# A change to a kernel

A Trainium2 kernel in Tile. Each change is traced through the code before it is run; then its result is given, and at the end why.

## The inputs

From the reference program:

~~~python
D_MODEL = 1024
BATCH = 1
SEQ = 1024
DEPTH = 1
HEAD_DIM = 64
DIL_PAIRS = ((128, 1), (512, 4), (2048, 16))
N_DIL_GROUPS = len(DIL_PAIRS)
HEADS_PER_DIL_GROUP = 4
N_DIL_HEADS = N_DIL_GROUPS * HEADS_PER_DIL_GROUP
DIL_WIDTH = N_DIL_HEADS * HEAD_DIM
DIL_OUT_WIDTH = HEADS_PER_DIL_GROUP * HEAD_DIM
N_FOX_HEADS = 8
FOX_WIDTH = N_FOX_HEADS * HEAD_DIM
FOX_BLOCK = 128
N_BRANCHES = 2
D_FF = -(-8 * D_MODEL // (3 * 256)) * 256
RMS_EPS = 1e-6
NEG_INF = -1e30
ATTN_SCALE = HEAD_DIM ** -0.5
IN_COLS = 3 * DIL_WIDTH + 3 * FOX_WIDTH + N_FOX_HEADS + N_BRANCHES * D_MODEL
kernel_name = 'hybrid_dilated_fox_gated_block'
_drawn_inputs = setup_inputs
def setup_inputs(seed: int = 0) -> dict:
    key = jax.random.key(seed)
    ks = jax.random.split(key, 13)
    f32 = jnp.float32
    def dense(k, shape, fan_in, gain=1.0):
        return jax.random.normal(k, shape, f32) * (gain * fan_in ** -0.5)
    return {
        'x': jax.random.normal(ks[0], (BATCH, SEQ, D_MODEL), f32),
        'norm_mix_g': 1.0 + 0.01 * jax.random.normal(ks[1], (DEPTH, D_MODEL), f32),
        'w_in': dense(ks[2], (DEPTH, D_MODEL, IN_COLS), D_MODEL),
        'b_fgt': jax.random.uniform(ks[3], (DEPTH, N_FOX_HEADS), f32, 1.0, 4.0),
        'b_gate': 0.01 * jax.random.normal(ks[4], (DEPTH, N_BRANCHES * D_MODEL), f32),
        'w_dil_out': dense(ks[5], (DEPTH, DIL_OUT_WIDTH, D_MODEL), DIL_OUT_WIDTH),
        'w_fox_out': dense(ks[6], (DEPTH, FOX_WIDTH, D_MODEL), FOX_WIDTH),
        'w_out': dense(ks[7], (DEPTH, D_MODEL, D_MODEL), D_MODEL),
        'norm_ffn_g': 1.0 + 0.01 * jax.random.normal(ks[8], (DEPTH, D_MODEL), f32),
        'w_ffn_in': dense(ks[9], (DEPTH, D_MODEL, 2 * D_FF), D_MODEL),
        'w_ffn_down': dense(ks[10], (DEPTH, D_FF, D_MODEL), D_FF),
        'norm_final_g': 1.0 + 0.01 * jax.random.normal(ks[11], (D_MODEL,), f32),
    }
def setup_inputs(seed=0):
    import zlib
    import numpy as np
    out = dict(_drawn_inputs(seed))
    spreads = {}
    factors = {'norm_mix_g': 8.0, 'b_gate': 30.178, 'norm_ffn_g': 34.111, 'norm_final_g': 31.996}
    for name, (base, spread) in spreads.items():
        noise = np.random.default_rng([zlib.crc32(name.encode()), seed]).standard_normal(out[name].shape)
        drawn = base * np.exp(spread * noise) if base else spread * noise
        out[name] = __import__('jax').numpy.asarray(drawn.astype(out[name].dtype))
    for name, factor in factors.items():
        out[name] = (out[name] * factor).astype(out[name].dtype)
    return out
~~~

## The kernel

This version passes the check below. Parts that the changes do not touch are left out, as marked.

~~~python
from contextlib import ExitStack
import concourse.bass as bass
import concourse.tile as tile
from concourse import bass_isa, mybir
from concourse.masks import make_identity
from concourse._compat import with_exitstack
F32 = mybir.dt.float32
F32R = mybir.dt.float32r
I32 = mybir.dt.int32
AF = mybir.ActivationFunctionType
ALU = mybir.AluOpType
PSUM = bass.MemoryType.PSUM
P = 128
D = 1024
S = 1024
KT = D // P
NT = S // P
HALF = 512
DH = 64
SCALE = DH ** -0.5
EPS = 1e-6
DIL_W = 768
FOX_W = 512
FOX0 = 3 * DIL_W
# ... lines 25 to 28 left out
NEG = -1e30
BIG = 1e33
SLOPES = [2.0 ** (-8.0 * k / 12.0) for k in range(1, 13)]
class Pair:
    def __init__(self, hi, lo):
        self.hi, self.lo = hi, lo
    def __getitem__(self, idx):
        return Pair(self.hi[idx], self.lo[idx])
# ... lines 37 to 53 left out
):
# ... lines 55 to 57 left out
    def pool_of(name, bufs, side="left"):
        return tc.tile_pool(name=name, bufs=bufs, side=side, reuse_waits="tile")
    wpool = ctx.enter_context(tc.tile_pool(name="wpool", bufs=2))
    cpool = ctx.enter_context(tc.tile_pool(name="cpool", bufs=1))
    small = ctx.enter_context(tc.tile_pool(name="small", bufs=4))
    right = ctx.enter_context(tc.tile_pool(name="right", bufs=1, side="right")).tile([P, 88], F32, name="right")
# ... lines 64 to 68 left out
    dpool = ctx.enter_context(tc.tile_pool(name="dpool", bufs=1, space=bass.MemoryType.DRAM))
    o_dram = dpool.tile([6, P, S], F32, name="o_dram")
    uid = [0]
    def nm(s):
        uid[0] += 1
        return f"{s}_{uid[0]}"
    def pd():
        return psd.tile([P, HALF], F32, tag="d", name=nm("pd"))
    def split(hi, lo, src):
        nc.scalar.activation(out=hi, in_=src, func=AF.Copy)
        return nc.vector.tensor_tensor(out=lo, in0=src, in1=hi.bitcast(F32), op=ALU.subtract)
    def mm3(psum, w, m, start, stop):
        nc.tensor.matmul(psum, w.hi, m.hi, start=start, stop=False)
        nc.tensor.matmul(psum, w.hi, m.lo, start=False, stop=False)
        last_mm[0] = nc.tensor.matmul(psum, w.lo, m.hi, start=False, stop=stop)
    last_mm = [None]
    last_w = [None]
    def load_w(src, kt, n, tag="w", bufs=2, pool=None, chunk=None, rpool=None, rbufs=2, shared=0, between=None):
        pool = pool or wpool
        row = -(-n // P) * P
        hi = pool.tile([P, kt, row], F32R, tag=tag + "h", name=nm("wh"), bufs=bufs)
        lo = pool.tile([P, kt, row], F32R, tag=tag + "l", name=nm("wl"), bufs=bufs)
        chunk = chunk or n
        for c0 in range(0, n, chunk):
            cs = slice(c0, min(n, c0 + chunk))
            own = rpool and c0 >= shared
            raw = (rpool if own else wpool).tile([P, kt, cs.stop - c0], F32, tag="wr", name=nm("wr"),
                                                 bufs=rbufs if own else 2)
# ... lines 97 to 104 left out
    ones = cpool.tile([P, P], F32, name="ones")
# ... lines 106 to 130 left out
    def norm_transpose(xt, gain, hT, col, pool, by_sqrt, bufs=2):
# ... lines 132 to 137 left out
        for k0 in range(0, KT, 4):
# ... lines 139 to 162 left out
    hT_all = Pair(hT_t[:, 0], hT_t[:, 1])
    hT = [hT_all[:, :, hh * HALF:(hh + 1) * HALF] for hh in range(2)]
    g_dram = dpool.tile([2 * KT, P, S], F32, name="g_dram")
    fqk_dram = dpool.tile([2, 4, 2, P, S], F32, name="fqk_dram")
    vf_dram = dpool.tile([NT, P, FOX_W], F32, name="vf_dram")
    dqk_dram = dpool.tile([2, 3, 2, P, S], F32, name="dqk_dram")
    vd_dram = dpool.tile([3, NT, P, 256], F32, name="vd_dram")
    STR = ((1, 4, 8), (1, 8, 8))
# ... lines 171 to 175 left out
    def ahead(pool, c0, dst, dl=1, sc=1.0):
# ... lines 177 to 182 left out
        for hh in range(2):
            st = pool.tile([P, dl, n], F32, tag="fst", name=nm("fst"), bufs=2)
            nc.scalar.activation(out=st[:], in_=view(pf[hh][:], dl), func=AF.Copy, scale=sc)
            nc.scalar.dma_start(out=residues(dst, dl, hh), in_=st[:])
    def dil_cols(u, g, a):
        return a * DIL_W + g * 256 + u * P
    TWOS = [[(0, g, a) for g in range(2)] for a in range(2)] + [[(0, 2, a), (1, 0, a)] for a in range(2)]
    TWOS.append([(1, g, 0) for g in (1, 2)])
    BESIDE = [(1, g, 1) for g in (1, 2)]
    B11, B21 = hT[0][:, :4], hT[0][:, 4:]
    B12, B22 = hT[1][:, :4], hT[1][:, 4:]
    def raw_w(src):
        t = wpool.tile([P, KT, P], F32, tag="wr", name=nm("wr"), bufs=2)
# ... lines 196 to 201 left out
    def left_side(pool, rg, ru, bufs):
        def pair(k, tag, bufs):
            return Pair(*[pool.tile([P, k, P], F32R, tag=tag + n, name=nm("w" + n), bufs=bufs) for n in "hl"])
        def fill(w, raw):
# ... lines 206 to 223 left out
    def projections(pool, T, c, dst, dls, sc, hl=False):
        T1, T2, T3, T4 = T
        def put(i, hh, op):
            st = pool.tile([P, dls[i], HALF // dls[i]], F32, tag="qo", name=nm("qo"), bufs=4)
            op(st[:], dls[i])
            if hl:
                flat = st[:].rearrange("p r i -> p (r i)")
                hi = pool.tile([P, HALF], F32R, tag="qh", name=nm("qh"), bufs=2)
                split(hi[:], flat, flat)
                d = dst[i][:, :, hh * HALF:(hh + 1) * HALF]
                nc.scalar.dma_start(out=d[0], in_=hi[:].bitcast(F32))
                nc.gpsimd.dma_start(out=d[1], in_=flat)
            else:
                nc.gpsimd.dma_start(out=residues(dst[i], dls[i], hh), in_=st[:])
        cc, v2, v3 = [pool.tile([P, HALF], F32, tag=n, name=nm(n), bufs=1) for n in ("cc", "v2", "v3")]
        A1, S12, S34, A22 = left_side(pool, *[raw_w(w_in[:, c0:c0 + P]) for c0 in c], 1)
        b1, b2, b3 = pd(), pd(), pd()
        def copy(out, bank, r=1):
            nc.scalar.activation(out=out, in_=view(bank[:], r), func=AF.Copy, scale=sc)
        def join(out, bank, other, r=1):
            p, q = view(bank[:], r), view(other[:], r)
            if sc == 1.0:
                nc.vector.tensor_tensor(out=out, in0=p, in1=q, op=ALU.add)
            else:
                nc.vector.scalar_tensor_tensor(out=out, in0=p, scalar=sc, in1=q, op0=ALU.mult, op1=ALU.add)
        flat = view(cc[:], 1), view(v2[:], 1), view(v3[:], 1)
        prod(b1, A1[:, :4], B11, True)
        copy(flat[0], b1)
        prod(b2, S12[:, 4:], T2, True)
        join(flat[1], b2, cc)
        prod(b1, A1[:, 4:], B21)
        put(0, 0, lambda o, r: copy(o, b1, r))
        prod(b2, S34[:, :4], T3)
        join(flat[2], b2, cc)
        prod(b3, S12[:, :4], T1, True)
        put(1, 1, lambda o, r: join(o, b3, v3, r))
        prod(b2, A22, T4)
        put(1, 0, lambda o, r: join(o, b2, cc, r))
        prod(b3, S34[:, 4:], B22)
        put(0, 1, lambda o, r: join(o, b3, v2, r))
# ... lines 264 to 267 left out
    half = [slice(0, 64), slice(64, 128)]
    def finish(pool, po, den, o):
        dn = pool.tile([P, HALF], F32, tag="den", name=nm("den"), bufs=1)
# ... lines 271 to 273 left out
        nc.vector.tensor_tensor(out=dn[:], in0=den[:], in1=rn[:], op=ALU.mult)
        nc.vector.scalar_tensor_tensor(out=dn[:], in0=dn[:], scalar=2.0, in1=rn[:],
                                       op0=ALU.subtract, op1=ALU.mult)
        nc.vector.scalar_tensor_tensor(out=o, in0=po[:], scalar=-1.0, in1=dn[:],
                                       op0=ALU.mult, op1=ALU.mult)
    def turns(ops):
        done = []
        for two in zip(*ops[::-1]):
            for o, a, b in two:
# ... lines 283 to 286 left out
                else:
                    with tc.issue_after(done[0].ins), tc.issue_after(done[1].ins):
                        mm()
    lf = cpool.tile([P, NT, 8], F32, name="lf")
    negc = cpool.tile([P, NT, 8], F32, name="negc")
    w0_ctx = pool_of("w0", 1, side="right")
    w0pool = w0_ctx.__enter__()
    def load_wv(w, cols):
        for c0, n, at in cols:
            raw = wpool.tile([P, KT, n], F32, tag="wr" if n == P else "wf", name=nm("wr"), bufs=2 if n == P else 1)
            nc.sync.dma_start(out=raw[:], in_=w_in[:, c0:c0 + n].rearrange("(k p) c -> p k c", p=P))
            last = split(w.hi[:, :, at:at + n], w.lo[:, :, at:at + n], raw[:])
        return last
    with pool_of("foxv", 2) as vpool:
        xts = []
        def load_x():
            i = len(xts)
            if i < NT:
                xts.append(vpool.tile([P, D], F32, tag="xt", name=nm("xt"), bufs=4))
                nc.sync.dma_start(out=xts[i][:], in_=x[i * P:(i + 1) * P, :])
        load_x()
        gain1 = load_gain(vpool, norm_mix_g)
        nc.gpsimd.memset(ones[:], 1.0)
        bg = cpool.tile([P, 16], F32, name="bg")
        bf = cpool.tile([P, 8], F32, name="bf")
        nc.gpsimd.dma_start(out=bf[0:1, :], in_=b_fgt[0:1, :])
        with nc.allow_non_contiguous_dma("per-partition gate bias"):
            nc.gpsimd.dma_start(out=bg[:], in_=b_gate[0].rearrange("(k p) -> p k", p=P))
        nc.gpsimd.partition_broadcast(bf[:], bf[0:1, :])
        wv = load_w(w_in[:, FOX0 + 2 * FOX_W:FGT0], KT, FOX_W, tag="wv", bufs=1, pool=vpool,
                    chunk=P, rpool=vpool, rbufs=3, shared=2 * P, between=load_x)
        def values(i):
            hh, c = divmod(i * P, HALF)
            st = vpool.tile([P, FOX_W], F32, tag="vst", name=nm("vst"), bufs=2)
            n = 256 if i < 2 else FOX_W
            for c0 in range(0, FOX_W, n):
                pv = pd()
                for k in range(KT):
                    mm3(pv[:, :n], hT[hh][:, k, c:c + P], wv[:, k, c0:c0 + n], k == 0, k == KT - 1)
                nc.vector.tensor_copy(st[:, c0:c0 + n], pv[:, :n])
            nc.gpsimd.dma_start(out=vf_dram[i], in_=st[:])
        for i in range(NT):
            load_x()
            hh, c = divmod(i * P, HALF)
            norm_transpose(xts[i][:], gain1, hT[hh], c, vpool, False)
            if i == NT - 3:
                w0 = Pair(*[w0pool.tile([P, KT, 264], F32R, name=nm("w0"), bufs=1) for _ in range(2)])
                load_wv(w0, [(2 * DIL_W, 128, 0), (2 * DIL_W + 128, 128, 128), (FGT0, 8, 256)])
# ... lines 335 to 479 stand in the diff
                pt = pd()
                kj = kx[e][:, j * P:(j + 1) * P]
                nc.tensor.matmul(pt[:, HALF - n:], kj, qx[e][:, qs], start=True, stop=False)
                nc.tensor.matmul(pt[:, HALF - n:], kj, ql[e][:, qs], start=False, stop=True)
                Lj = L[:, off[j]:off[j + 1]]
                c0 = HALF - width[j]
                nc.scalar.activation(out=Lj, in_=pt[:, c0:], func=AF.Identity,
                                     bias=negc[:, j, h:h + 1])
                if j >= 4 * b:
                    nc.gpsimd.affine_select(out=Lj[:, :P], in_=Lj[:, :P], compare_op=ALU.is_ge,
                                            fill=NEG, base=0, pattern=[[1, P]], channel_multiplier=-1)
                if j == 0:
                    if b == 0:
                        nc.vector.tensor_copy(Mx[:, :P], Lj[:, :P])
# ... lines 494 to 500 stand in the diff
            nj = 4 * b + 4
            runs = [(j, j + 2) for j in range(0, 4 * b, 2)] + [(j, j + 1) for j in range(4 * b, nj)]
            for j0, j1 in runs:
                Lr = L[:, off[j0]:off[j1]]
                n = j1 - j0
                c0 = HALF - width[j0]
                if n == 1:
                    nc.vector.tensor_tensor(out=Lr, in0=Lr, in1=Mx[:, c0:], op=ALU.subtract)
# ... lines 509 to 515 stand in the diff
                c0 = HALF - width[j]
                if j == 1 and c0:
                    nc.vector.tensor_copy(Mx[:, :c0], L[:, :c0])
                prev = L[:, c0:HALF] if j == 1 else Mx[:, c0:]
                nc.vector.tensor_tensor(out=Mx[:, c0:], in0=prev, in1=L[:, off[j]:off[j + 1]], op=ALU.add)
        def fox_values(pool, scs, pr, b):
            nj = 4 * b + 4
            for sc in scs:
                fox_exp(sc, b)
            po, den = pd(), pd()
# ... lines 526 to 550 stand in the diff
        for u, g, a in BESIDE:
            ahead(fpool, dil_cols(u, g, a), dqk_dram[u, g, a], STR[a][g], (SCALE, 1.0)[a])
        vd, last_pv = [None, None, None], [None]
# ... lines 554 to 570 stand in the diff
                pts = [pd(), pd()]
                ms = [P if j < NT - 1 else 64 for j in range(4 * jj, 4 * jj + 4)]
                turns([[(pts[e][:, i * P:i * P + m], rows(0, 1, e)[:, 0, j * P:(j + 1) * P],
                         rows(0, 0, e)[:, 0, j * P + b:j * P + 2 * m:2])
                        for i, (j, m) in enumerate(zip(range(4 * jj, NT), ms))] for e in range(2)])
                for e in range(2):
                    for a, m, w in ((0, 4, P),) if jj == 0 else ((0, 3, P), (3, 1, 64)):
                        nc.vector.scalar_tensor_tensor(
                            out=L0[e][:, 4 * jj + a:4 * jj + a + m, :w], scalar=-SLOPES[2 * u + e],
                            in0=R0[:, b:2 * w:2].unsqueeze(1).broadcast_to([P, m, w]),
                            in1=pts[e][:, a * P:a * P + m * w].rearrange("p (a c) -> p a c", a=m),
                            op0=ALU.mult, op1=ALU.add)
            pts = [pd(), pd()]
            turns([[(pts[e][:, i * P:(i + 1) * P], rows(2, 1, e)[:, b + 2 * i], rows(2, 0, e)[:, b + 2 * i])
                    for i in range(4)] for e in range(2)])
            for e in range(2):
                nc.vector.scalar_tensor_tensor(
                    out=L2[e][:], in0=R2[:].unsqueeze(1).broadcast_to([P, 4, P]), scalar=-SLOPES[8 + 2 * u + e],
                    in1=pts[e][:].rearrange("p (a c) -> p a c", a=4), op0=ALU.mult, op1=ALU.add)
            for r2 in range(2):
                r = b + 2 * r2
                pts = [pd(), pd()]
                turns([[(pts[e][:, kb * 256:kb * 256 + 256], rows(1, 1, e)[:, r + 4 * kb], rows(1, 0, e)[:, r])
                        for kb in range(2)] for e in range(2)])
                for e in range(2):
                    nc.vector.scalar_tensor_tensor(
                        out=L1[e][:, r2], in0=R1[:], scalar=-4.0 * SLOPES[4 + 2 * u + e],
                        in1=pts[e][:].rearrange("p (k i) -> p k i", k=2), op0=ALU.mult, op1=ALU.add)
# ... lines 599 to 609 stand in the diff
            nc.vector.tensor_copy(M0[:, 0], L0[:, 0, :64])
            nc.vector.tensor_tensor(out=M0[:, 1:], in0=L0[:, 1:, :64], in1=L0[:, :NT - 1, 64:], op=op)
            nc.vector.tensor_tensor(out=M2, in0=M2, in1=L2[:], op=op)
            for kb in range(2):
                nc.vector.tensor_tensor(out=M1, in0=M1, in1=L1[:, :, kb], op=op)
        def dil_exp(sc):
            L0, L1, L2, Mx = sc
            M0, M1, M2 = by_query(Mx)
            nc.vector.tensor_tensor(out=L0[:, :, :64], in0=L0[:, :, :64], in1=M0, op=ALU.subtract)
            nc.vector.tensor_tensor(out=L0[:, :NT - 1, 64:], in0=L0[:, :NT - 1, 64:], in1=M0[:, 1:],
                                    op=ALU.subtract)
            nc.scalar.activation(out=L0[:, :NT - 1], in_=L0[:, :NT - 1], func=AF.Exp)
            nc.scalar.activation(out=L0[:, NT - 1, :64], in_=L0[:, NT - 1, :64], func=AF.Exp)
            nc.vector.tensor_tensor(out=L2[:], in0=L2[:], in1=M2, op=ALU.subtract)
            nc.scalar.activation(out=L2[:], in_=L2[:], func=AF.Exp)
            for kb in range(2):
                nc.vector.tensor_tensor(out=L1[:, :, kb], in0=L1[:, :, kb], in1=M1, op=ALU.subtract)
            nc.scalar.activation(out=L1[:], in_=L1[:], func=AF.Exp)
            over_keys(sc, ALU.add)
        def dil_values(pool, scs, u, b):
            for sc in scs:
                dil_exp(sc)
            po, den = pd(), pd()
            todo = []
            for e in (1, 0):
                L0, L1, L2, _ = scs[e]
                p0, p1, p2 = po[half[e], :], *[po[half[e], :].rearrange(*v, **n) for *v, n in (
                    ("p (i r) -> p r i", dict(r=2)), ("p (m c) -> p c m", dict(c=4)))]
                one = [(p1[:, r2], 1, b + 2 * r2 + 4 * kb, L1[:, r2, kb]) for r2 in range(2) for kb in range(2)]
                one += [(p2[:, c2], 2, b + 2 * c2, L2[:, c2]) for c2 in range(4)]
                for j in range(NT):
                    m = P if j < NT - 1 else 64
                    one.append((p0[:, j * 64:j * 64 + m], 0, j, L0[:, j, :m]))
                todo.append(one)
            n = len(todo[0])
            for i in range(n):
                for e, one in zip((1, 0), todo):
                    dst, g, tt, src = one[i]
# ... lines 648 to 672 stand in the diff
                    ring["L1"] += [ov2[:, i * S:(i + 1) * S].rearrange("p (a b c) -> p a b c", a=2, b=2)
                                   for i in range(2)]
                if pend:
# ... lines 676 to 681 stand in the diff
            ahead(fpool, GATE0 + n * P, g_dram[n])
    with pool_of("gates", 2) as mpool:
        def land():
            return mpool.tile([P, S], F32, tag="land", name=nm("land"), bufs=4)
        ohl = {}
        def load_o(br, c0, n):
            o = Pair(mpool.tile([P, n, S], F32R, name=nm("oh"), bufs=1),
                     mpool.tile([P, n, S], F32R, name=nm("ol"), bufs=1))
            for c in range(n):
                raw = land()
                nc.gpsimd.dma_start(out=raw[:], in_=o_dram[c0 + c])
                if br == 0:
                    split(*[t[:, c].rearrange("p (i b) -> p b i", b=2) for t in (o.hi, o.lo)],
                          raw[:].rearrange("p (b i) -> p b i", b=2))
                else:
                    split(o.hi[:, c], o.lo[:, c], raw[:])
            ohl[br] = o
        def merge(br, dt):
            gt = land()
            nc.sync.dma_start(out=gt[:], in_=g_dram[br * KT + dt])
            nc.scalar.activation(out=gt[:], in_=gt[:], func=AF.Sigmoid,
                                 bias=bg[:, br * 8 + dt:br * 8 + dt + 1])
            if br == 1:
                ms[dt] = mpool.tile([P, S], F32, tag="m", name=nm("m"), bufs=LAG + 2)
            def evac(hh, pt):
                hs = slice(hh * HALF, (hh + 1) * HALF)
                m, g = ms[dt][:, hs], gt[:, hs]
                if br == 1:
                    nc.vector.tensor_tensor(out=m, in0=pt[:], in1=g, op=ALU.mult)
                else:
                    nc.vector.tensor_tensor(out=g, in0=pt[:], in1=g, op=ALU.mult)
                    nc.vector.tensor_tensor(out=m, in0=m, in1=g, op=ALU.add)
                    split(hT[hh].hi[:, dt], hT[hh].lo[:, dt], m)
            wsrc, kt = ((w_dil_out, 2), (w_fox_out, 4))[br]
            w = load_w(wsrc[:, dt * P:(dt + 1) * P], kt, P)
# ... lines 717 to 719 left out
        for n, (br, dt) in enumerate(merge_order):
# ... lines 721 to 723 left out
    f_ctx.__exit__(None, None, None)
    x1_dram = dpool.tile([NT, P, D], F32, name="x1_dram")
    x_ctx = pool_of("xpool", 1, side="right")
    x1 = x_ctx.__enter__().tile([P, NT, D], F32, name="x1")
    with pool_of("wout", 2) as mpool:
        gain2 = load_gain(mpool, norm_ffn_g)
        for c0 in range(0, D, HALF):
            ws = []
            for hh in range(2):
                pts = [pd() for _ in range(4)]
                def mms(t, k):
                    mm3(pts[t][:], hT[hh][:, k, t * P:(t + 1) * P], ws[k // 2][:, k % 2], k == 0, k == KT - 1)
                def take(t):
                    xs = x1[:, 4 * hh + t, c0:c0 + HALF]
                    nc.vector.tensor_tensor(out=xs, in0=pts[t][:], in1=xs, op=ALU.add)
                    if c0 > 0:
                        nc.scalar.dma_start(out=x1_dram[4 * hh + t], in_=x1[:, 4 * hh + t, :])
                        norm_transpose(x1[:, 4 * hh + t, :], gain2, hT[hh], t * P, mpool, True, 4)
                if hh == 0:
                    for k in range(KT):
                        if k % 2 == 0:
                            src = w_out[k * P:(k + 2) * P, c0:c0 + HALF]
# ... lines 746 to 762 left out
    t_ctx = pool_of("comb", 1)
    tT = t_ctx.__enter__().tile([P, 2, 3, 4, HALF], F32R, name="tT")
    T2, T3, T4 = [Pair(tT[:, 0, i], tT[:, 1, i]) for i in range(3)]
    T1 = B12
# ... lines 767 to 770 left out
    f1 = k_ctx.__enter__().tile([P, 4, HALF], F32, name="f1")
    with pool_of("first", 2) as fpool:
# ... lines 773 to 790 left out
        f2, f3, f4 = [fpool.tile([P, 4, HALF], F32, name=nm("f"), bufs=1) for _ in range(3)]
        def vec(out, p, q, op=ALU.subtract):
            nc.vector.tensor_tensor(out=out[:], in0=p[:], in1=q[:], op=op)
        def back(out, b):
            vec(out, b.hi.bitcast(F32), b.lo.bitcast(F32), ALU.add)
# ... lines 796 to 810 left out
    with pool_of("up", 1) as fpool:
        def tmp(n):
            return fpool.tile([P, HALF], F32, tag=n, name=nm(n), bufs=1)
# ... lines 814 to 844 left out
    groups, at = [], 0
# ... lines 846 to 848 left out
    with pool_of("down", 1) as fpool:
        acc = fpool.tile([P, NT, D], F32, name="acc", bufs=1)
        for gi, grp in enumerate(groups):
            last = gi == len(groups) - 1
# ... lines 853 to 911 left out
    for i, (shape, dtype) in enumerate(_OUTS):
# ... lines 913 to 919 left out
~~~

## The check

Each version is built for the chip and then run in the instruction-level simulator with its race detector on. The run must end, and the outputs must be finite and agree with the reference within bounds. A version can fail by a data race, a semaphore race, a deadlock, NaN or inf, wrong values, a read of memory that it has not written, or a refusal by the build. The simulator fills memory that was never written with NaN and refuses most reads of bytes that still belong to an earlier tile. Tile gives a tile its slot at its first write; tiles of one tag take their slots in the order in which the code first writes them, while other ready work may be reordered; a deadlock over slots is found when the kernel is built.

## Change 1, to the kernel above

~~~diff
--- before.py
+++ after.py
@@ -335,145 +335,150 @@
             if i > 0:
                 values(i - 1)
         values(NT - 1)
-    with pool_of("comb1", 1) as tpool:
-        T3, T2, T1, T4 = [Pair(t[:, 0], t[:, 1]) for t in (
-            tpool.tile([P, 2, 4, HALF], F32R, name=nm("tT")) for _ in range(4))]
-        T = T1, T2, T3, T4
-        def form(k0):
-            ks = slice(k0, k0 + 2)
-            f1, f2, f3, f4 = [wpool.tile([P, 2, HALF], F32, tag=t, name=nm("f"), bufs=2)
-                              for t in ("wh", "wh", "wl", "wl")]
-            def vec(out, p, q, op=ALU.subtract):
-                nc.vector.tensor_tensor(out=out[:], in0=p[:], in1=q[:], op=op)
-            def back(out, b):
-                vec(out, b.hi[:, ks].bitcast(F32), b.lo[:, ks].bitcast(F32), ALU.add)
-            def keep(t, f):
-                split(t.hi[:, ks], t.lo[:, ks], f[:])
-            back(f3, B11)
-            back(f2, B12)
-            back(f4, B22)
-            vec(f1, f2, f3)
-            keep(T1, f1)
-            vec(f2, f4, f2)
-            keep(T3, f2)
-            vec(f4, f4, f1)
-            keep(T2, f4)
-            back(f3, B21)
-            vec(f3, f3, f4)
-            keep(T4, f3)
-        with pool_of("dilv", 1) as vpool:
-            sts = [vpool.tile([P, 512], F32, name=nm("vst"), bufs=1) for _ in range(2)]
-            w12 = Pair(*[vpool.tile([P, KT, 512], F32R, name=nm("wv"), bufs=1) for _ in range(2)])
-            last = load_wv(w12, [(2 * DIL_W + 256 + i * P, P, i * P) for i in range(4)])
-            for g0, w, n in ((0, w0, 264), (1, w12, 512)):
-                for tt in range(NT):
-                    pv = pd()
-                    for k in range(KT):
-                        st = hT_all[:, k, tt * P:(tt + 1) * P] if g0 == 0 else hT_all[:, k, tt::8]
-                        mm3(pv[:, :n], st, w[:, k, :n], k == 0, k == KT - 1)
-                    st = sts[tt % 2]
-                    m = n // 256 * 256
-                    nc.scalar.activation(out=st[:, :m], in_=pv[:, :m], func=AF.Copy)
-                    if g0 == 0:
-                        nc.vector.tensor_tensor(out=lf[:, tt, :], in0=pv[:, 256:264], in1=bf[:], op=ALU.add)
-                        nc.scalar.dma_start(out=vd_dram[0, tt], in_=st[:, :m])
-                    else:
-                        nc.scalar.dma_start(out=vd_dram[1:3, tt].rearrange("g p c -> p g c"),
-                                            in_=st[:].rearrange("p (g c) -> p g c", g=2))
-            with tc.issue_after(last.ins):
-                form(0)
-                form(2)
-        w0_ctx.__exit__(None, None, None)
-        def decay(sums, az, u, t1, tot):
-            nc.gpsimd.memset(sums[:], 1.0)
-            nc.gpsimd.affine_select(out=sums[:, 0], in_=sums[:, 0], compare_op=ALU.is_ge, fill=0.0, base=0,
+    t_ctx = pool_of("comb1", 1)
+    tpool = t_ctx.__enter__()
+    def place(n, name, dtype=F32R):
+        return tpool.tile([P, 2 * S], dtype, tag=f"T{n}", name=name, bufs=1)
+    T = [Pair(*[place(2 * n + i, nm("tT"))[:].rearrange("p (k c) -> p k c", k=4) for i in range(2)]) for n in range(4)]
+    T1, T2, T3, T4 = T
+    def form(k0):
+        ks = slice(k0, k0 + 2)
+        f1, f2, f3, f4 = [wpool.tile([P, 2, HALF], F32, tag=t, name=nm("f"), bufs=2)
+                          for t in ("wh", "wh", "wl", "wl")]
+        def vec(out, p, q, op=ALU.subtract):
+            nc.vector.tensor_tensor(out=out[:], in0=p[:], in1=q[:], op=op)
+        def back(out, b):
+            vec(out, b.hi[:, ks].bitcast(F32), b.lo[:, ks].bitcast(F32), ALU.add)
+        def keep(t, f):
+            split(t.hi[:, ks], t.lo[:, ks], f[:])
+        back(f3, B11)
+        back(f2, B12)
+        back(f4, B22)
+        vec(f1, f2, f3)
+        keep(T1, f1)
+        vec(f2, f4, f2)
+        keep(T3, f2)
+        vec(f4, f4, f1)
+        keep(T2, f4)
+        back(f3, B21)
+        vec(f3, f3, f4)
+        keep(T4, f3)
+    with pool_of("dilv", 1) as vpool:
+        sts = [vpool.tile([P, 512], F32, name=nm("vst"), bufs=1) for _ in range(2)]
+        w12 = Pair(*[vpool.tile([P, KT, 512], F32R, name=nm("wv"), bufs=1) for _ in range(2)])
+        last = load_wv(w12, [(2 * DIL_W + 256 + i * P, P, i * P) for i in range(4)])
+        for g0, w, n in ((0, w0, 264), (1, w12, 512)):
+            for tt in range(NT):
+                pv = pd()
+                for k in range(KT):
+                    st = hT_all[:, k, tt * P:(tt + 1) * P] if g0 == 0 else hT_all[:, k, tt::8]
+                    mm3(pv[:, :n], st, w[:, k, :n], k == 0, k == KT - 1)
+                st = sts[tt % 2]
+                m = n // 256 * 256
+                nc.scalar.activation(out=st[:, :m], in_=pv[:, :m], func=AF.Copy)
+                if g0 == 0:
+                    nc.vector.tensor_tensor(out=lf[:, tt, :], in0=pv[:, 256:264], in1=bf[:], op=ALU.add)
+                    nc.scalar.dma_start(out=vd_dram[0, tt], in_=st[:, :m])
+                else:
+                    nc.scalar.dma_start(out=vd_dram[1:3, tt].rearrange("g p c -> p g c"),
+                                        in_=st[:].rearrange("p (g c) -> p g c", g=2))
+        with tc.issue_after(last.ins):
+            form(0)
+            form(2)
+    w0_ctx.__exit__(None, None, None)
+    def decay(sums, az, u, t1, tot):
+        nc.gpsimd.memset(sums[:], 1.0)
+        nc.gpsimd.affine_select(out=sums[:, 0], in_=sums[:, 0], compare_op=ALU.is_ge, fill=0.0, base=0,
+                                pattern=[[1, P]], channel_multiplier=-1)
+        z = lf[:].rearrange("p a b -> p (a b)")
+        nc.vector.tensor_scalar(out=t1[:], in0=z, scalar1=-1.0, scalar2=None, op0=ALU.mult)
+        nc.vector.tensor_tensor(out=az[:], in0=z, in1=t1[:], op=ALU.min)
+        nc.scalar.activation(out=az[:], in_=az[:], func=AF.Exp)
+        nc.vector.tensor_scalar(out=u[:], in0=az[:], scalar1=1.0, scalar2=None, op0=ALU.add)
+        nc.vector.tensor_scalar(out=t1[:], in0=u[:], scalar1=-1.0, scalar2=None, op0=ALU.add)
+        nc.vector.tensor_tensor(out=az[:], in0=az[:], in1=t1[:], op=ALU.subtract)
+        nc.vector.reciprocal(out=t1[:], in_=u[:])
+        nc.vector.tensor_tensor(out=az[:], in0=az[:], in1=t1[:], op=ALU.mult)
+        nc.scalar.activation(out=u[:], in_=u[:], func=AF.Ln)
+        nc.vector.tensor_tensor(out=az[:], in0=az[:], in1=u[:], op=ALU.add)
+        nc.vector.scalar_tensor_tensor(out=z, in0=z, scalar=0.0, in1=az[:],
+                                       op0=ALU.min, op1=ALU.subtract)
+        pc = pd()
+        nc.tensor.matmul(pc[:, 0:64], sums[:, 0], z, start=True, stop=True)
+        nc.tensor.matmul(pc[:, 64:128], sums[:, 1], z, start=True, stop=True)
+        nc.vector.tensor_copy(tot[:], pc[:, 64:128].rearrange("p (a b) -> p a b", a=NT))
+        for i in range(1, NT - 1):
+            nc.vector.tensor_tensor(out=tot[:, i, :], in0=tot[:, i, :], in1=tot[:, i - 1, :], op=ALU.add)
+        nc.vector.tensor_scalar(out=negc[:, 0, :], in0=pc[:, 0:8], scalar1=-1.0, scalar2=None,
+                                op0=ALU.mult)
+        nc.vector.scalar_tensor_tensor(out=negc[:, 1:, :],
+                                       in0=pc[:, 8:64].rearrange("p (a b) -> p a b", b=8), scalar=-1.0,
+                                       in1=tot[:, 0:NT - 1, :], op0=ALU.mult, op1=ALU.subtract)
+    with pool_of("proj", 1) as upool:
+        cums = [upool.tile([P] + d, F32, name=n, bufs=1) for n, d in (
+            ("sums", [2, P]), ("az", [NT * 8]), ("u", [NT * 8]), ("t1", [NT * 8]), ("tot", [NT, 8]))]
+        for pr in range(0, 4, 2):
+            for a in range(2):
+                c0 = FOX0 + a * FOX_W + pr * P
+                projections(upool, T, (c0, c0 + P), [fqk_dram[a, pr + i] for i in range(2)], (1, 1),
+                            (SCALE, 1.0)[a], True)
+            if pr == 0:
+                decay(*cums)
+        for two in TWOS:
+            projections(upool, T, [dil_cols(*t) for t in two], [dqk_dram[t] for t in two],
+                        [STR[a][g] for u, g, a in two], (SCALE, 1.0)[two[0][2]])
+    def quarter(t, i, n=S):
+        return t[:, i * n:(i + 1) * n]
+    qx, kx, ql = [[quarter(t, e) for e in range(2)] for t in (place(4, "qx"), place(5, "kx"), place(2, "ql"))]
+    mx, dl1, dl2 = [place(n, name, F32) for n, name in ((3, "mx"), (6, "dl1"), (7, "dl2"))]
+    v_half = [place(n, nm("v"), F32)[:] for n in range(2)]
+    vf = [v.rearrange("p (t a b d) -> p t a b d", t=NT // 2, a=4, b=2) for v in v_half]
+    def maxima(b):
+        return [quarter(mx, 2 * b + e, HALF) for e in range(2)]
+    f_ctx = pool_of("beside", 1, "right")
+    fpool = f_ctx.__enter__()
+    with pool_of("attention", 1) as apool:
+        R0 = apool.tile([P, 256], F32, name="R0", bufs=1)
+        R1 = apool.tile([P, 2, 256], F32, name="R1", bufs=1)
+        R2 = apool.tile([P, P], F32, name="R2", bufs=1)
+        def tables():
+            ri, r1 = quarter(dl2, 0, 256).bitcast(I32), quarter(dl2, 1, HALF).bitcast(I32)
+            odd, oddf = quarter(dl2, 2, P).bitcast(I32), quarter(dl2, 3, P)
+            r1 = r1.rearrange("p (a c) -> p a c", a=2)
+            nc.gpsimd.iota(out=ri, pattern=[[1, 256]], base=0, channel_multiplier=-1)
+            nc.vector.tensor_copy(R0[:], ri)
+            nc.vector.tensor_scalar(out=R2[:], in0=R0[:, :P], scalar1=8.0, scalar2=None, op0=ALU.mult)
+            nc.gpsimd.affine_select(out=R0[:], in_=R0[:], compare_op=ALU.is_ge, fill=BIG, base=0,
+                                    pattern=[[1, 256]], channel_multiplier=-1)
+            nc.gpsimd.affine_select(out=R0[:], in_=R0[:], compare_op=ALU.is_ge, fill=BIG, base=P,
+                                    pattern=[[-1, 256]], channel_multiplier=1)
+            nc.gpsimd.affine_select(out=R2[:], in_=R2[:], compare_op=ALU.is_ge, fill=BIG, base=0,
                                     pattern=[[1, P]], channel_multiplier=-1)
-            z = lf[:].rearrange("p a b -> p (a b)")
-            nc.vector.tensor_scalar(out=t1[:], in0=z, scalar1=-1.0, scalar2=None, op0=ALU.mult)
-            nc.vector.tensor_tensor(out=az[:], in0=z, in1=t1[:], op=ALU.min)
-            nc.scalar.activation(out=az[:], in_=az[:], func=AF.Exp)
-            nc.vector.tensor_scalar(out=u[:], in0=az[:], scalar1=1.0, scalar2=None, op0=ALU.add)
-            nc.vector.tensor_scalar(out=t1[:], in0=u[:], scalar1=-1.0, scalar2=None, op0=ALU.add)
-            nc.vector.tensor_tensor(out=az[:], in0=az[:], in1=t1[:], op=ALU.subtract)
-            nc.vector.reciprocal(out=t1[:], in_=u[:])
-            nc.vector.tensor_tensor(out=az[:], in0=az[:], in1=t1[:], op=ALU.mult)
-            nc.scalar.activation(out=u[:], in_=u[:], func=AF.Ln)
-            nc.vector.tensor_tensor(out=az[:], in0=az[:], in1=u[:], op=ALU.add)
-            nc.vector.scalar_tensor_tensor(out=z, in0=z, scalar=0.0, in1=az[:],
-                                           op0=ALU.min, op1=ALU.subtract)
-            pc = pd()
-            nc.tensor.matmul(pc[:, 0:64], sums[:, 0], z, start=True, stop=True)
-            nc.tensor.matmul(pc[:, 64:128], sums[:, 1], z, start=True, stop=True)
-            nc.vector.tensor_copy(tot[:], pc[:, 64:128].rearrange("p (a b) -> p a b", a=NT))
-            for i in range(1, NT - 1):
-                nc.vector.tensor_tensor(out=tot[:, i, :], in0=tot[:, i, :], in1=tot[:, i - 1, :], op=ALU.add)
-            nc.vector.tensor_scalar(out=negc[:, 0, :], in0=pc[:, 0:8], scalar1=-1.0, scalar2=None,
-                                    op0=ALU.mult)
-            nc.vector.scalar_tensor_tensor(out=negc[:, 1:, :],
-                                           in0=pc[:, 8:64].rearrange("p (a b) -> p a b", b=8), scalar=-1.0,
-                                           in1=tot[:, 0:NT - 1, :], op0=ALU.mult, op1=ALU.subtract)
-        with pool_of("proj", 1) as upool:
-            cums = [upool.tile([P] + d, F32, name=n, bufs=1) for n, d in (
-                ("sums", [2, P]), ("az", [NT * 8]), ("u", [NT * 8]), ("t1", [NT * 8]), ("tot", [NT, 8]))]
-            for pr in range(0, 4, 2):
-                for a in range(2):
-                    c0 = FOX0 + a * FOX_W + pr * P
-                    projections(upool, T, (c0, c0 + P), [fqk_dram[a, pr + i] for i in range(2)], (1, 1),
-                                (SCALE, 1.0)[a], True)
-                if pr == 0:
-                    decay(*cums)
-            for two in TWOS:
-                projections(upool, T, [dil_cols(*t) for t in two], [dqk_dram[t] for t in two],
-                            [STR[a][g] for u, g, a in two], (SCALE, 1.0)[two[0][2]])
-    f_ctx = pool_of("beside", 1)
-    fpool = f_ctx.__enter__()
-    R0 = fpool.tile([P, 256], F32, name="R0", bufs=1)
-    R1 = fpool.tile([P, 2, 256], F32, name="R1", bufs=1)
-    R2 = fpool.tile([P, P], F32, name="R2", bufs=1)
-    with pool_of("dilm", 1) as mpool:
-        ri = mpool.tile([P, 256], I32, name="ri", bufs=1)
-        nc.gpsimd.iota(out=ri[:], pattern=[[1, 256]], base=0, channel_multiplier=-1)
-        nc.vector.tensor_copy(R0[:], ri[:])
-        nc.vector.tensor_scalar(out=R2[:], in0=R0[:, :P], scalar1=8.0, scalar2=None, op0=ALU.mult)
-        nc.gpsimd.affine_select(out=R0[:], in_=R0[:], compare_op=ALU.is_ge, fill=BIG, base=0,
-                                pattern=[[1, 256]], channel_multiplier=-1)
-        nc.gpsimd.affine_select(out=R0[:], in_=R0[:], compare_op=ALU.is_ge, fill=BIG, base=P,
-                                pattern=[[-1, 256]], channel_multiplier=1)
-        nc.gpsimd.affine_select(out=R2[:], in_=R2[:], compare_op=ALU.is_ge, fill=BIG, base=0,
-                                pattern=[[1, P]], channel_multiplier=-1)
-        odd = mpool.tile([P, P], I32, name="odd", bufs=1)
-        oddf = mpool.tile([P, P], F32, name="oddf", bufs=1)
-        nc.vector.tensor_scalar(out=odd[:], in0=ri[:, :P], scalar1=1, scalar2=None, op0=ALU.bitwise_and)
-        nc.vector.tensor_copy(oddf[:], odd[:])
-        nc.vector.scalar_tensor_tensor(out=R2[:], in0=oddf[:], scalar=BIG, in1=R2[:],
-                                       op0=ALU.mult, op1=ALU.add)
-        r1 = mpool.tile([P, 2, 256], I32, name="r1", bufs=1)
-        nc.gpsimd.iota(out=r1[:], pattern=[[-1, 2], [1, 256]], base=0, channel_multiplier=-2)
-        nc.vector.tensor_copy(R1[:], r1[:])
-        nc.gpsimd.affine_select(out=R1[:], in_=R1[:], compare_op=ALU.is_ge, fill=BIG, base=0,
-                                pattern=[[-1, 2], [1, 256]], channel_multiplier=-2)
-        nc.gpsimd.affine_select(out=R1[:], in_=R1[:], compare_op=ALU.is_ge, fill=BIG, base=P,
-                                pattern=[[1, 2], [-1, 256]], channel_multiplier=2)
-    with pool_of("attention", 1) as apool:
-        def fox_qk(pool, ql, pr):
-            qx = [pool.tile([P, S], F32R, tag=f"qx{e}", name=nm("qx"), bufs=1) for e in range(2)]
-            kx = [pool.tile([P, S], F32R, tag=f"kx{e}", name=nm("kx"), bufs=1) for e in range(2)]
+            nc.vector.tensor_scalar(out=odd, in0=ri[:, :P], scalar1=1, scalar2=None, op0=ALU.bitwise_and)
+            nc.vector.tensor_copy(oddf[:], odd)
+            nc.vector.scalar_tensor_tensor(out=R2[:], in0=oddf, scalar=BIG, in1=R2[:],
+                                           op0=ALU.mult, op1=ALU.add)
+            nc.gpsimd.iota(out=r1, pattern=[[-1, 2], [1, 256]], base=0, channel_multiplier=-2)
+            nc.vector.tensor_copy(R1[:], r1)
+            nc.gpsimd.affine_select(out=R1[:], in_=R1[:], compare_op=ALU.is_ge, fill=BIG, base=0,
+                                    pattern=[[-1, 2], [1, 256]], channel_multiplier=-2)
+            nc.gpsimd.affine_select(out=R1[:], in_=R1[:], compare_op=ALU.is_ge, fill=BIG, base=P,
+                                    pattern=[[1, 2], [-1, 256]], channel_multiplier=2)
+        def fox_qk(pr):
             eng = nc.gpsimd if pr == 0 else nc.scalar
             for e in range(2):
                 q, k = [fqk_dram[a, pr, :, half[e], :] for a in range(2)]
                 for to, src in ((kx, k), (qx, (q[0], q[0]))):
                     for i in range(2):
-                        eng.dma_start(out=to[e][half[i], :].bitcast(F32), in_=src[i])
-                eng.dma_start(out=ql[e][:DH, :].bitcast(F32), in_=q[1])
-            return qx, ql, kx
-        def fox_scores(pool, qk, h, b):
-            qx, ql, kx = qk
+                        eng.dma_start(out=to[e][half[i]].bitcast(F32), in_=src[i])
+                eng.dma_start(out=ql[e][:DH].bitcast(F32), in_=q[1])
+        def fox_scores(pool, h, b):
             e = h % 2
             nj = 4 * b + 4
             width = [HALF - P * max(0, j - 4 * b) for j in range(nj)]
             off = [sum(width[:j]) for j in range(nj + 1)]
             L = pool.tile([P, off[nj]], F32, tag=f"L{b}", name=nm("L"), bufs=2)
-            Mx = pool.tile([P, HALF], F32, tag="Mx", name=nm("Mx"), bufs=4)
+            Mx = maxima(b)[e]
             for j in range(nj):
                 n = max(width[j], 256)
                 qs = slice((b + 1) * HALF - n, (b + 1) * HALF)
@@ -494,7 +499,7 @@
                 else:
                     prev = L[:, c0:HALF] if j == 1 else Mx[:, c0:]
                     nc.vector.tensor_tensor(out=Mx[:, c0:], in0=prev, in1=Lj, op=ALU.max)
-            nc.gpsimd.partition_all_reduce(Mx[:], Mx[:], P, bass_isa.ReduceOp.max)
+            nc.gpsimd.partition_all_reduce(Mx, Mx, P, bass_isa.ReduceOp.max)
             return L, Mx, width, off
         def fox_exp(sc, b):
             L, Mx, width, off = sc
@@ -509,7 +514,7 @@
                 else:
                     L3 = Lr.rearrange("p (a c) -> p a c", a=n)
                     nc.vector.tensor_tensor(out=L3, in0=L3,
-                                            in1=Mx[:].unsqueeze(1).broadcast_to([P, n, HALF]),
+                                            in1=Mx.unsqueeze(1).broadcast_to([P, n, HALF]),
                                             op=ALU.subtract)
                 nc.scalar.activation(out=Lr, in_=Lr, func=AF.Exp)
             for j in range(1, nj):
@@ -526,25 +531,25 @@
             for j in range(nj - 1, -1, -1):
                 for e in (1, 0):
                     L, _, width, off = scs[e]
-                    nc.tensor.matmul(po[half[e], HALF - width[j]:], vf[:, j, pr, e], L[:, off[j]:off[j + 1]],
+                    nc.tensor.matmul(po[half[e], HALF - width[j]:], vf[j // 4][:, j % 4, pr, e], L[:, off[j]:off[j + 1]],
                                      start=(j == nj - 1), stop=(j == 0), skip_group_check=True)
             for e in (1, 0):
-                nc.tensor.matmul(den[half[e], :], ones[:, :64], scs[e][1][:], start=True, stop=True)
+                nc.tensor.matmul(den[half[e], :], ones[:, :64], scs[e][1], start=True, stop=True)
             o = pool.tile([P, HALF], F32, tag="o", name=nm("o"), bufs=2)
             finish(pool, po, den, o[:])
             nc.gpsimd.dma_start(out=o_dram[2 + pr, :, b * HALF:(b + 1) * HALF], in_=o[:])
         pend = None
-        ql = [apool.tile([P, S], F32R, tag=f"ql{e}", name=f"ql{e}", bufs=1) for e in range(2)]
-        for e in range(2):
-            nc.vector.memset(ql[e][DH:, :].bitcast(F32), 0.0)
         for pr in range(4):
-            qk = fox_qk(apool, ql, pr)
+            fox_qk(pr)
             if pr == 0:
-                vf = apool.tile([P, NT, 4, 2, DH], F32, tag="v", name="vf", bufs=1)
-                nc.gpsimd.dma_start(out=vf[:].rearrange("p t a b d -> p t (a b d)"),
-                                    in_=vf_dram.rearrange("t p c -> p t c"))
+                for e in range(2):
+                    nc.vector.memset(ql[e][DH:].bitcast(F32), 0.0)
+                for i, t in enumerate(vf):
+                    nc.gpsimd.dma_start(out=t.rearrange("p t a b d -> p t (a b d)"),
+                                        in_=vf_dram[4 * i:4 * i + 4].rearrange("t p c -> p t c"))
+                tables()
             for b in range(2):
-                unit = [fox_scores(apool, qk, 2 * pr + e, b) for e in range(2)], pr, b
+                unit = [fox_scores(apool, 2 * pr + e, b) for e in range(2)], pr, b
                 if pend:
                     fox_values(apool, *pend)
                 pend = unit
@@ -554,17 +559,16 @@
         def load_vd(g):
             nc.gpsimd.dma_start(out=vd[g].rearrange("p t a b d -> p t (a b d)"),
                                 in_=vd_dram[g].rearrange("t p c -> p t c"))
-        def dil_qk(pool, u):
+        def dil_qk(u):
             qk = [[None, None] for _ in range(3)]
             for g in range(3):
                 for a in range(2):
-                    qk[g][a] = pool.tile([P, STR[a][g], S // STR[a][g]], F32, tag=f"{'q' if g else 'k'}{'l' if g > 1 else 'x'}{a}",
-                                         name=nm("dqk"), bufs=1)
-                    nc.scalar.dma_start(out=qk[g][a][:].rearrange("p r i -> p (r i)"), in_=dqk_dram[u, g, a])
+                    qk[g][a] = (kx, qx, ql)[g][a].bitcast(F32).rearrange("p (r i) -> p r i", r=STR[a][g])
+                    nc.scalar.dma_start(out=qk[g][a].rearrange("p r i -> p (r i)"), in_=dqk_dram[u, g, a])
             return qk
         def dil_scores(pool, qk, u, b):
             L0, L2, L1 = [ring[n][2 * b:2 * b + 2] for n in ("L0", "L2", "L1")]
-            Mx = [pool.tile([P, HALF], F32, tag="Mx", name=nm("Mx"), bufs=4) for e in range(2)]
+            Mx = maxima(b)
             def rows(g, a, e):
                 return qk[g][a][half[e]]
             for jj in range(2):
@@ -599,11 +603,11 @@
             scs = list(zip(L0, L1, L2, Mx))
             for sc in scs:
                 over_keys(sc, ALU.max)
-                nc.gpsimd.partition_all_reduce(sc[3][:], sc[3][:], P, bass_isa.ReduceOp.max)
+                nc.gpsimd.partition_all_reduce(sc[3], sc[3], P, bass_isa.ReduceOp.max)
             return scs
         def by_query(Mx):
-            return (Mx[:].rearrange("p (a c) -> p a c", a=NT), Mx[:].rearrange("p (i r) -> p r i", r=2),
-                    Mx[:].rearrange("p (m c) -> p c m", c=4))
+            return (Mx.rearrange("p (a c) -> p a c", a=NT), Mx.rearrange("p (i r) -> p r i", r=2),
+                    Mx.rearrange("p (m c) -> p c m", c=4))
         def over_keys(sc, op):
             L0, L1, L2, Mx = sc
             M0, M1, M2 = by_query(Mx)
@@ -648,25 +652,24 @@
                     last_pv[0] = nc.tensor.matmul(dst, vd[g][:, tt, u, e], src, start=(i == 0), stop=(i == n - 1),
                                                   skip_group_check=True)
             for e in (1, 0):
-                nc.tensor.matmul(den[half[e], :], ones[:, :64], scs[e][3][:], start=True, stop=True)
+                nc.tensor.matmul(den[half[e], :], ones[:, :64], scs[e][3], start=True, stop=True)
             o = pool.tile([P, HALF], F32, tag="o", name=nm("o"), bufs=2)
             finish(pool, po, den, o[:])
             nc.gpsimd.dma_start(out=o_dram[u, :, b * HALF:(b + 1) * HALF], in_=o[:])
-        dims = dict(L0=[NT, P], L2=[4, P], L1=[2, 2, 256])
-        ring = {n: [apool.tile([P] + d, F32, tag=n if n == "L0" else "d" + n, name=nm(n), bufs=4 if n == "L2" else 2)
-                    for _ in range(4 if n == "L2" else 2)] for n, d in dims.items()}
+        ring = {"L0": [apool.tile([P, NT, P], F32, tag="L0", name=nm("L0"), bufs=2) for _ in range(2)],
+                "L1": [quarter(dl1, i).rearrange("p (a b c) -> p a b c", a=2, b=2) for i in range(2)],
+                "L2": [quarter(dl2, i, HALF).rearrange("p (a b) -> p a b", a=4) for i in range(4)]}
         def over():
             return apool.tile([P, 3 * S], F32, tag="L1", name=nm("over"), bufs=2)
         for u in range(2):
-            qk = dil_qk(apool, u)
+            qk = dil_qk(u)
             for b in range(2):
                 scs = dil_scores(apool, qk, u, b)
                 if u == b == 0:
                     fox_values(apool, *pend)
                     pend = None
-                    vd01 = apool.tile([P, 2, NT, 2, 2, DH], F32, tag="v", name="vd01", bufs=1)
                     ov1, ov2 = over(), over()
-                    vd[:] = vd01[:, 0], vd01[:, 1], ov1[:, :2 * S].rearrange("p (t a b d) -> p t a b d", t=NT, a=2, b=2)
+                    vd[:] = [t.rearrange("p (t a b d) -> p t a b d", t=NT, a=2, b=2) for t in (*v_half, ov1[:, :2 * S])]
                     for g in range(3):
                         load_vd(g)
                     ring["L0"] += [t.rearrange("p (a b) -> p a b", a=NT) for t in (ov1[:, 2 * S:], ov2[:, 2 * S:])]
@@ -676,6 +679,7 @@
                     dil_values(apool, *pend)
                 pend = scs, u, b
         dil_values(apool, *pend)
+    t_ctx.__exit__(None, None, None)
     for i, (br, dt) in enumerate(merge_order):
         n = br * KT + dt
         with tc.issue_after(last_pv[0].ins) if i == 2 * KT - 1 else ExitStack():
~~~

### Trace

1. The diff, hunk by hunk.
 - `comb1` becomes a hand-entered left pool with tags `T0`..`T7`, each tile `[P, 2 * S]`, bufs=1. `form`, `dilv`, `decay` and `proj` are dedented.
 - A second tile per tag holds `qx`, `kx`, `ql`, `mx`, `dl1`, `dl2` and two `v_half`.
 - `beside` moves to the right side. `R0`, `R1`, `R2` move to `attention`, and `dilm` becomes `tables()` on `dl2`.
 - `fox_qk`, `fox_scores` and `fox_exp` use fixed slices. The V tile is split in two, and the `ql` memset moves after the first `fox_qk`.
 - `dil_qk`, `Mx`, `ring` and `vd` use the fixed slices.
 - `t_ctx.__exit__` comes before the gate `ahead` calls.

2. Do the new `T` pairs have the old shapes? `place(2 * n + i, ...)` with n=0..3 and i=0,1 gives tags 0..7, each of 2048 columns. `rearrange("p (k c) -> p k c", k=4)` gives `[P, 4, 512]`, matching the old `[:, 0]` of `[P, 2, 4, HALF]`. The old unpack order was T3, T2, T1, T4; the new one is T1..T4, and `T = T1, T2, T3, T4` agrees. `form(0)` and `form(2)` fill k 0..1 and 2..3 of each hi and lo by `split`. The body of `form` is unchanged, so all of T is written before `projections`.

3. Can the second tile of a tag deadlock or overwrite a live operand? The tags of the second set are 4, 5, 2, 3, 6, 7, 0, 1: each once. The last code reads of the first set are in the `TWOS` call to `projections`. Nothing printed later reads the old T: the later names T2..T4 are rebound in `comb`, and `BESIDE` goes through `ahead`, which previously ran after `comb1` had closed. So each first tile's release depends only on instructions earlier in code order, and the new first writes wait for it. No cycle arises: a projection never waits on an attention tile.

4. Space. Attention formerly held qx 8 KiB, kx 8, ql 8, v 16, Mx 4×2=8, dL1 2×4=8, dL2 4×2=8: 64 KiB. The eight T tags hold 8×8=64 KiB. The `R` tables move from `beside` to `attention`: 1+2+0.5 KiB, net zero. `dilm` disappears. In `gates` the tables are now gone, and comb1 has exited. `beside` was not open during `dilv` or `proj`, and is not now. No growth is found.

5. Is the pool nesting still last-in first-out? Left: comb1, then dilv (closed), proj (closed), attention (closed), then `t_ctx.__exit__`, then gates. Right: `right`, w0 entered and exited before `beside`; `f_ctx.__exit__` follows gates and precedes `x_ctx`, also right. `w0_ctx.__exit__` still stands ahead of `proj`. The name `t_ctx` is rebound only after its exit. The order holds.

6. Fox query and key tiles. `quarter(t, e)` gives columns 0:1024 and 1024:2048, `[P, S]`. `fox_qk` writes `kx` and `qx` in both partition halves, and `ql[e][:DH]`. Who writes `ql` partitions 64..127? `nc.vector.memset(ql[e][DH:].bitcast(F32), 0.0)` under `pr == 0`, now after the DMAs but before the first `fox_scores`. The partitions are disjoint from the DMA's. For pr=1..3 only `[:DH]` is rewritten, so the zeros persist. The next pair's DMA into the same bytes is later in code than `fox_scores(pr, b=1)`, so it is a tracked write after read.

7. Does a fixed `mx` get overwritten while pending? `maxima(b)` is quarter 2b+e of 512 columns: b=0 uses 0:1024, b=1 uses 1024:2048. Trips: scores(0,0), scores(0,1), values(0,0), scores(1,0), values(0,1), scores(1,1), values(1,0). Quarters of b=0 are rewritten by scores(1,0) only after values(0,0) read them in the `den` matmul. At the end, pending is (3,1) in the upper half while `dil_scores(u=0,b=0)` uses the lower half; then `fox_values` runs, then b=1. The dilated loop keeps the same lag. Initial contents: for b=0, j=0 writes `:P` and j=1 writes `128:`; for b=1, j=1 writes all 512. No unwritten column is reduced.

8. `tables()` scratch in `dl2`. `ri` is columns 0:256; `odd` is 256:384; `oddf` is 384:512; `r1` is 512:1024. They are disjoint. `ri` comes from the iota before `R0` and `odd` read it; `r1` from the second iota before `R1` reads it. The integer operands are bitcast views of a 4-byte tile, so widths match. All are SBUF, legal for GpSimd. Each `affine_select` works in its own partitions, so the Trainium skill's warning about Pool instructions reading another core's partitions is not touched here. `dil_scores` first writes L2 into `dl2` after these reads in code order. Outside `tables()`, R tables are read only in `dil_scores`, inside `attention`.

9. V halves. `"p (t a b d)"` with t=4, a=4, b=2 gives d=64: 2048 columns. `vf_dram[4 * i:4 * i + 4]` is `[4, P, 512]`, going to `[P, 4, 512]`. The read `vf[j // 4][:, j % 4, pr, e]`: j=0 is half 0 slot 0, j=3 half 0 slot 3, j=7 half 1 slot 3. That equals the old token tile j. For `vd`, t=8, a=2, b=2 gives d=64 over 2048 columns for `v_half` and `ov1[:, :2 * S]`. `load_vd` follows `fox_values(apool, *pend)`, the last reader of vf, and the first `dil_values` comes later still.

10. `dil_qk`. `(kx, qx, ql)[g][a]` is the old tag rule: g=0 `kx`, g=1 `qx`, g=2 `ql`. `p (r i)` with r=1,4,8 or 1,8,8 yields the old shapes; `rows(g, a, e)` indexes partitions first as before. The F32 view matches the old F32 tiles. The whole `[P, S]` is loaded, so the stale fox zeros are overwritten. For u=1 the loads come after `dil_scores(u=0,b=1)`; `dil_values` does not read qk.

11. Ring. L1: `quarter(dl1, i)` is 1024 = 2×2×256. L2: four 512-column pieces, 4×128. b=0 takes `[0:2]`; b=1 takes L2 `[2:4]` and the L1 and L0 entries appended from `ov1` and `ov2` before it. ov1 is split into vd[2] in 0:2048 and L0 in 2048:3072; ov2 into L1 0:2048 and L0 2048:3072. Reuse for u=1, b=0 comes after `dil_values(0,0)`. This is safe.

12. Leftover `[:]` forms. `Mx` is now an access pattern; `Mx.unsqueeze`, `Mx.rearrange`, `partition_all_reduce(Mx, Mx, ...)` and the `den` operands `scs[e][1]`, `scs[e][3]` all take access patterns directly. Context uses such as `L2[:]` and `Mx[:, c0:]` slice a view legally.

13. Weighing. No fault survived. The riskiest access is the reuse of tags `T0`..`T7` by long-lived tiles rewritten in place. It closes because every old T reader lies in the `TWOS` loop ahead, and each in-place rewrite follows its reader in code, as with `fox_values(apool, *pend)` before `load_vd(g)`. The body of `ahead` is partly left out, a small residue along with pool placement on the right. The forecast is a pass.

Verdict before the run: it passes the check (chance of passing: 86 in 100).

### Result

The version passed the check. It also gave the right result on a Trainium2 chip.

## Why change 1 passed

A near version deadlocked:

~~~text
DeadlockException: Deadlock detected!
Tile ql_2467 (needed by I-2491, InstDMACopy from kernel.py::474) is waiting for a slot of tag 'T2' of pool 'comb1' (bufs=1); all of that tag's slots are held by ql_2466.
Tile kx_2465 (needed by I-2487, InstDMACopy from kernel.py::473) is waiting for a slot of tag 'T5' of pool 'comb1' (bufs=1); all of that tag's slots are held by kx_2464.
Tile qx_2463 (needed by I-2489, InstDMACopy from kernel.py::473) is waiting for a slot of tag 'T4' of pool 'comb1' (bufs=1); all of that tag's slots are held by qx_2462.
[cut]
~~~

From that version to this one:

~~~diff
--- before.py
+++ after.py
@@ -336,5 +336,5 @@
                 values(i - 1)
         values(NT - 1)
-    t_ctx = tc.tile_pool(name="comb1", bufs=1)
+    t_ctx = pool_of("comb1", 1)
     tpool = t_ctx.__enter__()
     def place(n, name, dtype=F32R):
@@ -430,5 +430,5 @@
     def quarter(t, i, n=S):
         return t[:, i * n:(i + 1) * n]
-    qx, kx, ql = [[quarter(place(n, name), e) for e in range(2)] for n, name in ((4, "qx"), (5, "kx"), (2, "ql"))]
+    qx, kx, ql = [[quarter(t, e) for e in range(2)] for t in (place(4, "qx"), place(5, "kx"), place(2, "ql"))]
     mx, dl1, dl2 = [place(n, name, F32) for n, name in ((3, "mx"), (6, "dl1"), (7, "dl2"))]
     v_half = [place(n, nm("v"), F32)[:] for n in range(2)]
~~~

The easiest place to break was slot handover in `comb1`. `place` asks for `tag=f"T{n}"` with `bufs=1`, so one tile of a tag may be live at a time. The line that keeps this right is `[[quarter(t, e) for e in range(2)] for t in (place(4, "qx"), place(5, "kx"), place(2, "ql"))]`: `place` runs once per tag, and both `e` values are slices of that one `[P, 2 * S]` tile.

The near version wrote `quarter(place(n, name), e) for e in range(2)`, so `place` ran twice per tag. Its message says `kx_2465`, needed by `InstDMACopy` I-2487, waits for the `T5` slot held by `kx_2464`, and likewise `qx_2463` on `T4` and `ql_2467` on `T2`. The first tile cannot be released: `kx[0]` is read and rewritten through every later `pr` and by `dil_qk`, and the scores that read it there write tiles of tag `d`, which are first written in code order, behind those of the `e` = 1 scores, which need `kx[1]`. The holders named are the sibling tiles, not the earlier Strassen tiles. The other line that differs, `t_ctx = pool_of("comb1", 1)`, passes `reuse_waits="tile"` and keeps `bufs=1`; the printed message does not bear on it.

In the passing version each tag has one old tile, last read in `projections` under `TWOS`, and one new tile first written later. No later work of the old tile waits on the new one. The rule, a tile takes its slot at first write and `bufs` bounds the live tiles, comes from the section "The check" and the message.

The trace in hindsight. Step 3 decided it: the second set's tags are "each once", and the old readers precede them. It did not quote the `for t in (place(...)...)` line that makes this true. One statement is false: step 13, "every old T reader lies in the `TWOS` loop ahead". The `for pr in range(0, 4, 2)` loop also passes `T` to `projections`, four calls; both loops stand before the new tiles, so the conclusion holds. The sums of step 4 recount to 64 KiB on both sides. The pass settles the doubt about the left-out body of `ahead` and `beside` on the right side, for this kernel.

To carry over. When separate tiles are merged into slices of one tile in a `bufs=1` tag, check that the comprehension calls the allocator once per tag and slices the result, and that the tag's previous tile has its last reader before the new tile's first write.
